# A change to a kernel

A Trainium2 kernel in Tile. Each change is traced through the code before it is run; then its result is given, and at the end why.

## The inputs

From the reference program:

~~~python
D_MODEL = 1024
BATCH = 1
SEQ = 512
DEPTH = 2
N_A = DEPTH // 2
N_B = DEPTH - N_A
N_HEADS = 16
HEAD_DIM = D_MODEL // N_HEADS
CONV_W = 31
FFN_DIM = 2816
FFN_CONV_W = 3
PLE_DIM = 256
Q_BLOCK = 128
LN_EPS = 1e-5
DN_ALPHA = (2.0 * DEPTH) ** 0.25
DN_BETA = (8.0 * DEPTH) ** -0.25
DEPTH_2 = 1
HEAD_DIM_2 = 64
ROPE_DIM = HEAD_DIM_2 // 4
ROPE_THETA = 500000.0
DIFF_HEADS = 4
DIFF_V_DIM = 2 * HEAD_DIM_2
NSA_HEADS = 8
NSA_KV_HEADS = 2
NSA_GROUP = NSA_HEADS // NSA_KV_HEADS
N_BRANCH = 3
CMP_BLOCK = 32
CMP_STRIDE = 16
CMP_HIDDEN = 4 * HEAD_DIM_2
SEL_BLOCK = 64
SEL_TOP_N = 16
WINDOW = 512
D_FF = 2816
SEL_Q_CHUNK = 64
MIX_WIDTH = DIFF_HEADS * DIFF_V_DIM + NSA_HEADS * HEAD_DIM_2
IN_SIZES = (DIFF_HEADS * 2 * HEAD_DIM_2, DIFF_HEADS * 2 * HEAD_DIM_2, DIFF_HEADS * DIFF_V_DIM,
            NSA_HEADS * HEAD_DIM_2) + (NSA_KV_HEADS * HEAD_DIM_2,) * 6 + (NSA_HEADS * N_BRANCH,)
IN_WIDTH = sum(IN_SIZES)
EPS = 1e-6
NEG_INF = -1e30
FORCE_SCORE = 1e9
def setup_inputs(seed=0):
    out = dict(first_inputs(seed))
    for name, value in second_inputs(seed + 1).items():
        if name != "x":
            out[name + "_2"] = value
    return out
def setup_inputs(seed=0):
    import zlib
    import numpy as np
    out = dict(_drawn_inputs(seed))
    spreads = {}
    factors = {'a_pw1_b': 4.302,
     'a_ln_g': 4.801,
     'a_ln_b': 4.452,
     'ffn_conv_b': 6.452,
     'lambda_k2_2': 40.875,
     'cmp_pe_k_2': 25.554,
     'a_pw2_b': 3.458}
    for name, (base, spread) in spreads.items():
        noise = np.random.default_rng([zlib.crc32(name.encode()), seed]).standard_normal(out[name].shape)
        drawn = base * np.exp(spread * noise) if base else spread * noise
        out[name] = jnp.asarray(drawn.astype(out[name].dtype))
    for name, factor in factors.items():
        out[name] = (out[name] * factor).astype(out[name].dtype)
    return out
~~~

## The kernel

This version passes the check below. Parts that the changes do not touch are left out, as marked.

~~~python
import math
from contextlib import ExitStack, contextmanager
import numpy as np
import concourse.bass as bass
import concourse.tile as tile
from concourse import mybir
from concourse.masks import make_identity
from concourse._compat import with_exitstack
F32 = mybir.dt.float32
F32R = mybir.dt.float32r
BF16 = mybir.dt.bfloat16
AF = mybir.ActivationFunctionType
OP = mybir.AluOpType
AX = mybir.AxisListType
P = 128
S = 512
D = 1024
F = 2816
ND = D // P
WCOLS = 4 * 264
# ... lines 21 to 26 stand in the diff
LN_EPS = 1e-5
EPS = 1e-6
A = (0, 256)
B = (256, 512)
FULL = (0, 512)
VEC = {}
def _vec_cols():
    at = 0
    for name, n in (
        ("pw1_b", 16), ("dw_w", ND * CONV_W), ("dw_b", ND), ("aln_g", ND), ("aln_b", ND),
        ("pw2_b", ND), ("mix_g0", ND), ("mix_g1", ND), ("mix_b0", ND), ("mix_b1", ND),
        ("fcw0", 3 * NF), ("fcw1", 3 * NF), ("fcb0", NF), ("fcb1", NF),
        ("ffn_g0", ND), ("ffn_g1", ND), ("ffn_b0", ND), ("ffn_b1", ND),
        ("f1pre", ND), ("f1post", ND), ("mpre", ND), ("mpost", ND), ("f2pre", ND), ("f2post", ND),
        ("subln", 1),
    ):
        VEC[name] = at
        at += n
    return at
NVEC = _vec_cols()
@with_exitstack
def body(ctx: ExitStack, tc: tile.TileContext, ins, outs, stop=99):
    nc = tc.nc
    PSUM = bass.MemoryType.PSUM
    cst = ctx.enter_context(tc.tile_pool(name="cst", bufs=1))
    wst = ctx.enter_context(tc.tile_pool(name="wst", bufs=3))
    wsp = ctx.enter_context(tc.tile_pool(name="wsp", bufs=NW))
    resp = ctx.enter_context(tc.tile_pool(name="res", bufs=1))
    tmp = ctx.enter_context(tc.tile_pool(name="tmp", bufs=2))
    class Pools:
        mm = z = zt = aux = more = nrm = None
        extra = turn = 0
    @contextmanager
    def banks(mm, aux, z=0, zt=0):
        with ExitStack() as es:
            for t, n in (("aux", aux), ("zt", zt), ("mm", mm), ("z", z)):
                if n:
                    setattr(Pools, t, es.enter_context(tc.tile_pool(name=f"ps_{t}", bufs=n, space=PSUM, reuse_waits="tile")))
            yield
    def bank(kind, name):
        return getattr(Pools, kind).tile([P, S], F32, name=name, tag=kind)
    @contextmanager
    def more_weights(n):
        with tc.tile_pool(name="wx", bufs=n, reuse_waits="tile") as Pools.more:
            Pools.extra, Pools.turn = n, 0
# ... lines 72 to 74 left out
    def dense():
        with banks(mm=6, aux=2), tc.tile_pool(name="nrm", bufs=2, reuse_waits="tile") as Pools.nrm:
            yield
    def sbuf(name):
        return tc.tile_pool(name=name, bufs=1, reuse_waits="tile")
    def mmps(name):
        return bank("mm", name)
    def zps(name):
        return bank("z", name)
    def auxps(name):
        return bank("aux", name)
    def wload(src, nk=8, eng=None, place=None):
# ... lines 87 to 89 left out
        if place:
            h, l = place
        else:
            pool = wsp if Pools.turn % (NW + Pools.extra) < NW else Pools.more
            Pools.turn += 1
            h = pool.tile([P, WCOLS], F32R, name="wh", tag="wh")
            l = pool.tile([P, WCOLS], F32R, name="wl", tag="wl")
        nc.scalar.activation(h[:, :n], w[:, :n], AF.Copy)
        (eng or nc.vector).tensor_sub(l[:, :n], w[:, :n], h[:, :n])
        return tuple(t[:, :n].rearrange("p (k b) -> p k b", k=nk) for t in (h, l))
    def gemm(acc, w, xs, c=FULL, k0=0, start=True, stop=True):
        h, l = w
        s = slice(*c)
# ... lines 103 to 107 left out
    def split(dst, src, c=FULL, eng=None):
        s = slice(*c)
        nc.scalar.activation(dst[0][:, s], src[:, s], AF.Copy)
        (eng or nc.vector).tensor_sub(dst[1][:, s], src[:, s], dst[0][:, s])
# ... lines 112 to 116 left out
    ident = cst.tile([P, P], F32, name="ident")
    make_identity(nc, ident)
# ... lines 119 to 130 left out
    def rstd_cols(var, out):
        nc.gpsimd.tensor_tensor(out, var, neghalf[:, :2], op=OP.pow)
    class LayerNorm:
        def __init__(self, ys, c):
            self.ys, self.c, self.s = ys, c, slice(*c)
# ... lines 136 to 145 left out
        def shift(self, y):
            if self.n == 0:
                yr = Pools.nrm.tile([P, 256], F32R, name="yr", tag="yr", bufs=1)
                nc.scalar.activation(yr, y, AF.Copy)
                cp = auxps("cshift")
                nc.tensor.matmul(cp[:, :256], ones_r, yr, start=True, stop=True)
                self.cs = Pools.nrm.tile([P, 256], F32, name="cs", tag="cs")
                nc.scalar.activation(self.cs, cp[:, :256], AF.Copy)
        def more(self, m, y):
            if self.n == 0:
                self.first = m
                nc.scalar.activation(self.s2, y, AF.Square)
            else:
                if self.n == 1:
                    nc.gpsimd.tensor_add(self.s1, self.ys[self.first][:, self.s], y)
# ... lines 161 to 166 left out
        def finish(self):
            tp = auxps("stat")
            for i in range(4):
                s = (self.s1, self.s2)[i // 2][:, i % 2 * P:(i % 2 + 1) * P]
                nc.tensor.matmul(tp[:, i:i + 1], s, inv[:, 1:2], start=i == 0, stop=i == 3, skip_group_check=True)
            mq = tmp.tile([P, 4], F32, name="mq", tag="mq")
            nc.vector.tensor_copy(mq, tp[:, :4])
            var = tmp.tile([P, 2], F32, name="var", tag="var")
            nc.vector.tensor_mul(var, mq[:, 0:2], mq[:, 0:2])
            nc.vector.scalar_tensor_tensor(var, mq[:, 2:4], LN_EPS, var, op0=OP.add, op1=OP.subtract)
            nc.vector.tensor_scalar_max(var, var, LN_EPS)
            rs = tmp.tile([P, 2], F32, name="rs", tag="rs")
            rstd_cols(var, rs)
            bp = auxps("bcast")
            for i in range(2):
                nc.tensor.transpose(bp[:, i * P:(i + 1) * P], mq[:, i:i + 1].to_broadcast([P, P]), ident)
            for i in range(2):
                nc.tensor.transpose(bp[:, (2 + i) * P:(3 + i) * P], rs[:, i:i + 1].to_broadcast([P, P]), ident)
            self.bc = tmp.tile([P, 2, 256], F32, name="bc", tag="bc")
            nc.scalar.activation(self.bc, bp.rearrange("p (a b) -> p a b", a=2), AF.Copy)
# ... lines 187 to 207 left out
    def rms_rows(s2, nb, i, bc):
        tp = auxps("stat")
        for j in range(nb):
            nc.tensor.matmul(tp[:, j:j + 1], s2[:, j * P:(j + 1) * P], inv[:, i:i + 1], start=j == 0, stop=j == nb - 1,
                             skip_group_check=True)
        st = tmp.tile([P, 4], F32, name="st", tag="st")
# ... lines 214 to 221 left out
    def rms_to_res(rn, g, after):
        bc = tmp.tile([P, 256], F32, name="rb", tag="bc")
# ... lines 224 to 229 left out
    class Rows:
        bc, by = None, None
# ... lines 232 to 236 left out
    def new_rows(c):
        if c is A:
            Rows.bc = resp.tile([P, S], F32, name="rows", tag="rows")
            Rows.by = {}
    def res_then_x(rn, g_post, g_pre):
        new_rows(rn.c)
        nx = RMSNorm(res, rn.c, nc.gpsimd)
# ... lines 244 to 248 left out
    def ln_then_x(ln, g, b, g_pre):
        new_rows(ln.c)
        ln.finish()
        nx = RMSNorm(res, ln.c, nc.gpsimd)
# ... lines 253 to 258 left out
    def tail(src, xs, evac, norm, after, nk=8, lag=8):
        na, nb = norm(A), norm(B)
        ws = {}
        for m in range(ND - lag):
            ps = mmps("pt")
# ... lines 264 to 267 left out
        for n, c in ((na, A), (nb, B)):
            for m in range(ND - lag, ND):
                if c is A:
                    ws[m] = wload(src(m), nk)
                ps = mmps("pt")
# ... lines 273 to 285 left out
    def conformer():
# ... lines 287 to 290 left out
        with more_weights(1), sbuf("conv") as cp:
            hp = [cp.tile([P, 30 + S], F32, name=f"hp{m}", tag=f"hp{m}") for m in range(ND)]
            ys = [cp.tile([P, S], F32, name=f"y{m}", tag=f"y{m}") for m in range(ND)]
            for m in range(ND):
                nc.gpsimd.memset(hp[m][:, :30], 0.0)
                pa, pg = mmps("pa"), mmps("pg")
# ... lines 297 to 302 left out
            def conv_pe(m, c, st=None):
                st = {} if st is None else st
                a0, a1 = c
                if st:
                    hh, hl, ds = st["h"]
                else:
                    hh, hl, ds = st["h"] = conv_pe_parts(m)
# ... lines 310 to 318 left out
            def conv_pe_parts(m):
                hh = cp.tile([P, 30 + S], F32R, name="hh", tag="hh", bufs=2)
                hl = cp.tile([P, 30 + S], F32R, name="hl", tag="hl", bufs=2)
# ... lines 322 to 378 left out
    def conformer_out():
        def evac(m, ps, c):
# ... lines 381 to 384 left out
    def ffn(i, after):
        with ExitStack() as es:
# ... lines 387 to 418 left out
                             fp.tile([P, S], F32R, name="hl", tag="hl", bufs=10))
# ... lines 420 to 427 left out
            for m in range(ND):
                pg, pp = mmps("pg"), mmps("pp")
# ... lines 430 to 435 left out
            def evac(m, ps, c):
# ... lines 437 to 439 left out
            for k0, k1 in ((0, 6), (6, 14)):
# ... lines 441 to 443 left out
                for m in range(ND):
                    po = mmps("po")
# ... lines 446 to 452 left out
    def sticks():
        with more_weights(2), sbuf("att") as ap:
# ... lines 455 to 463 left out
            os_ = res
# ... lines 465 to 469 left out
            def project(m, cs=(FULL,), st=None):
                st = {} if st is None else st
                for c in cs:
# ... lines 473 to 475 left out
                        qk[m] = [(ap.tile([P, S], F32R, name="ah", tag=f"{t}h", bufs=3),
                                  ap.tile([P, S], F32R, name="al", tag=f"{t}l", bufs=3)) for t in "qk"]
                    for i in range(2):
                        ps = mmps("pqk")
                        gemm(ps, st["w"][i], xs, c)
                        h, l = qk[m][i]
                        sc = 0.125 if i == 0 else 1.0
# ... lines 483 to 488 left out
            def values(m, jjs=(0, 1), st=None):
# ... lines 490 to 493 left out
                for jj in jjs:
                    pv = mmps("pv")
                    for j2 in range(2):
                        j = 2 * jj + j2
                        js = slice(j * P, (j + 1) * P)
# ... lines 499 to 506 left out
                    dst = vv[m][:, 2 * jj:2 * jj + 2]
# ... lines 508 to 512 left out
            def att_tile(n):
                return ap.tile([P, S], F32R, name=n, tag=n, bufs=8)
            UNITS = (((2, 0, 256),), ((1, 0, 128), (3, 384, 384)), ((0, 0, 0),))
            WIDTH = (256, 512, 512)
            def head(m, b):
                rows = slice(64 * b, 64 * b + 64)
                (qh, ql), (kh, kl) = ((h[rows], l[rows]) for h, l in qk[m])
                zs, Ls = [], {}
                for u, n in zip(UNITS, WIDTH):
                    z = zps("z")
                    for j, at, q0 in u:
                        js = slice(j * P, (j + 1) * P)
                        o = z[:, at:at + S - q0]
                        nc.tensor.matmul(o, kh[:, js], qh[:, q0:], start=at == 0, stop=False, skip_group_check=True)
                        nc.tensor.matmul(o, kh[:, js], ql[:, q0:], start=False, stop=False, skip_group_check=True)
                        nc.tensor.matmul(o, kl[:, js], qh[:, q0:], start=False, stop=True, skip_group_check=True)
                    zs.append(z)
                    e = tmp.tile([P, S], F32, name="e", tag="sg")
                    nc.scalar.activation(e[:, :n], z[:, :n], AF.Abs)
                    nc.scalar.activation(e[:, :n], e[:, :n], AF.Exp, scale=-1.0)
                    nc.scalar.activation(e[:, :n], e[:, :n], AF.Ln, bias=1.0)
                    nc.vector.scalar_tensor_tensor(e[:, :n], z[:, :n], 0.0, e[:, :n], op0=OP.max, op1=OP.add)
                    for j, at, q0 in u:
                        keep_later(e[:, at:at + P])
# ... lines 537 to 539 left out
                    for j, at, q0 in u:
                        Ls[j] = (lh, ll, at, q0)
                pav = auxps("pav")
                nmm = 0
                for u, n, z in zip(UNITS, WIDTH, zs):
                    for j, at, q0 in u:
                        for j2 in range(3, j - 1, -1):
                            lh, ll, at2, q2 = Ls[j2]
                            w = tri if j2 == j else ones
                            o = z[:, at + q2 - q0:at + S - q0]
                            for l in (lh, ll):
                                nc.tensor.matmul(o, w, l[:, at2:at2 + S - q2], start=False, stop=True, skip_group_check=True)
                    a = tmp.tile([P, S], F32, name="a", tag="ct")
                    nc.scalar.activation(a[:, :n], z[:, :n], AF.Exp)
                    for j, at, q0 in u:
                        keep_later(a[:, at:at + P])
                    ah, al = att_tile("ath"), att_tile("atl")
                    nc.vector.tensor_copy(ah[:, :n], a[:, :n])
                    nc.vector.tensor_sub(al[:, :n], a[:, :n], ah[:, :n])
                    for j, at, q0 in u:
                        w = vv[m][:, j, m % 2, 128 * b:128 * b + 128]
                        for t in (ah, al):
                            nc.tensor.matmul(pav[:, q0:], w, t[:, at:at + S - q0], start=nmm == 0, stop=nmm == 7,
                                             skip_group_check=True)
                            nmm += 1
                other = tmp.tile([P, S], F32, name="other", tag="bc")
                orow = slice(64 - 64 * b, 128 - 64 * b)
                nc.scalar.activation(other[rows], pav[orow], AF.Copy)
                nc.vector.tensor_add(os_[m][rows], pav[rows], other[rows])
            st = [project(0, (A,)), project(1, (A,)), values(0, (0,))]
            project(0, (B,), st[0])
            project(1, (B,), st[1])
            values(0, (1,), st[2])
            for m in range(ND):
                with tc.high_priority(offset=PRIO):
                    for b in range(2):
                        head(m, b)
# ... lines 577 to 580 left out
            for m in range(ND):
                x = tmp.tile([P, S], F32, name="x", tag="ct")
                nc.vector.tensor_add(x, xs[m][0], xs[m][1])
                split(xs[m], os_[m])
                nc.scalar.activation(res[m], x, AF.Copy, scale=ALPHA)
    def sticks_out(after):
        def evac(m, ps, c):
            c = slice(*c)
            nc.vector.tensor_add(res[m][:, c], res[m][:, c], ps[:, c])
        tail(lambda m: ins["wo"][m], xs, evac, lambda c: LayerNorm(res, c), after)
    def swiglu(n, after):
        with ExitStack() as es:
# ... lines 593 to 595 left out
            def up(f, c=FULL, st=None):
                st = {} if st is None else st
                s = slice(*c)
                if not st:
                    st["w"] = wload(ins[f"{n}_gate"][f]), wload(ins[f"{n}_up"][f])
                    hs[f] = (fp.tile([P, S], F32R, name="hh", tag="hh", bufs=9),
                             fp.tile([P, S], F32R, name="hl", tag="hl", bufs=9))
                pg, pu = mmps("pg"), mmps("pu")
                gemm(pg, st["w"][0], xs, c)
                gemm(pu, st["w"][1], xs, c)
                ct = tmp.tile([P, S], F32, name="ct", tag="ct")[:, :c[1] - c[0]]
                nc.vector.tensor_mul(ct, pg[:, s], Rows.bc[:, s])
                nc.scalar.activation(ct, ct, AF.Silu)
                nc.gpsimd.tensor_mul(ct, ct, Rows.bc[:, s])
                nc.vector.tensor_mul(ct, ct, pu[:, s])
                nc.scalar.activation(hs[f][0][:, s], ct, AF.Copy)
                nc.vector.tensor_sub(hs[f][1][:, s], ct, hs[f][0][:, s])
                return st
            st = [up(f, A) for f in range(HEAD)]
            for f in range(HEAD):
                up(f, B, st[f])
            f = HEAD
            for k0, k1 in ((0, 6), (6, 14)):
# ... lines 619 to 621 left out
                for m in range(ND):
                    po = mmps("po")
                    gemm(po, wload(ins[f"{n}_down"][m][:, k0:k1], k1 - k0), [hs[k] for k in range(k0, k1)])
                    if k0 == 0:
                        nc.scalar.activation(acc[m], po, AF.Copy)
                    else:
                        nc.vector.tensor_add(acc[m], acc[m], po)
# ... lines 629 to 631 left out
            def evac(m, ps, c):
                c = slice(*c)
                nc.vector.tensor_add(acc[m][:, c], acc[m][:, c], ps[:, c])
            tail(lambda m: ins[f"{n}_down"][m][:, 14:22], [hs[k] for k in range(14, 22)], evac,
                 lambda c: RMSNorm(acc, c), after)
    def mixer():
        with sbuf("mix") as mp:
            os_ = [mp.tile([P, S], F32, name=f"o{m}", tag=f"o{m}") for m in range(ND)]
            rope = mp.tile([P, 2, S], F32, name="rope")
            nc.sync.dma_start(rope, ins["rope"])
            for s in (slice(*A), slice(*B)):
                nc.vector.tensor_mul(rope[:, :, s], rope[:, :, s], Rows.bc[:, s].unsqueeze(1).to_broadcast([P, 2, 256]))
            swapf = tmp.tile([P, P], F32, name="swapf", tag="ct")
            nc.sync.dma_start(swapf, ins["swap"])
            swap = mp.tile([P, P], F32R, name="swap")
            nc.scalar.activation(swap, swapf, AF.Copy)
            cmaskf = tmp.tile([P, 2, 4, 32], F32, name="cmaskf", tag="sg")
            nc.sync.dma_start(cmaskf, ins["cmask"])
            cmask = mp.tile([P, 2, 4, 32], BF16, name="cmask")
            nc.vector.tensor_copy(cmask, cmaskf)
            identb = mp.tile([P, P], BF16, name="identb")
            nc.vector.tensor_copy(identb, ident)
            negf = tmp.tile([P, P], F32, name="negf", tag="bc")
            nc.gpsimd.memset(negf, 0.0)
            nc.gpsimd.affine_select(out=negf, in_=negf, pattern=[[-1, P]], compare_op=OP.is_ge, fill=-1e30,
                                    base=0, channel_multiplier=1)
            negb = mp.tile([P, P], BF16, name="negb")
            nc.vector.tensor_copy(negb, negf)
            lam4 = mp.tile([64, 4], F32, name="lam4")
            nc.sync.dma_start(lam4, ins["lam"])
            lamp = mp.tile([64, 2], F32, name="lamp")
            nc.vector.tensor_mul(lamp, lam4[:, 0:2], lam4[:, 2:4])
            ones64 = tmp.tile([64, P], F32, name="ones64", tag="bc")
            nc.gpsimd.memset(ones64, 1.0)
            pl = auxps("pl")
            nc.tensor.matmul(pl[:, :2], ones64, lamp, start=True, stop=True)
            lame = mp.tile([P, 2], F32, name="lame")
            nc.scalar.activation(lame, pl[:, :2], AF.Exp)
            nlam = mp.tile([P, 1], F32, name="nlam")
            nc.vector.tensor_sub(nlam, lame[:, 1:2], lame[:, 0:1])
# ... lines 672 to 689 stand in the diff
                u = tmp.tile([P, S], F32, name="u", tag="sg")[:, :n]
# ... lines 691 to 711 stand in the diff
                        wh, wl = (w[:, k % 4, :] for w in ws[k // 4])
                        xh, xl = xs[k]
                        nc.tensor.matmul(o, xh[:, t], wh, start=k == 0, stop=False)
# ... lines 715 to 783 stand in the diff
                vh, vl = st["v"]
# ... lines 785 to 801 stand in the diff
                hs = slice(h % 2 * P, (h % 2 + 1) * P)
                for j, q0, ah, al in turned(p0):
                    for w, a in ((vhl["v"][0], ah), (vhl["v"][0], al), (vhl["v"][1], ah)):
                        nc.tensor.matmul(pav[:, q0:], w[:, j, hs], a, start=n == 0, stop=n == 11,
                                         skip_group_check=True)
                        n += 1
                o = os_[h]
                nc.scalar.activation(o, pav, AF.Copy)
                sq = tmp.tile([P, S], F32, name="osq", tag="ct")
                nc.scalar.activation(sq, o, AF.Square)
                bc = tmp.tile([P, S], F32, name="obc", tag="bc")
                rms_rows(sq, 4, 0, bc)
# ... lines 814 to 824 stand in the diff
                ps = feat(12 + i, None)
                xp = wst.tile([P, WCOLS], F32, name="xp", tag="w")[:, :528].rearrange("p (g n) -> p g n", g=2)
                nc.gpsimd.memset(xp[:, :, 256:264], 0.0)
                xr = tmp.tile([P, S], F32, name="xr", tag="ct")
                nc.vector.tensor_mul(xr, ps, Rows.bc)
                for g in range(2):
                    src = xr[64 * g:64 * g + 64].rearrange("p (n two) -> p two n", two=2)
                    for par in range(2):
                        nc.scalar.activation(xp[64 * par:64 * par + 64, g, :256], src[:, par], AF.Copy)
# ... lines 834 to 840 stand in the diff
                    nc.scalar.activation(hl[:, :, 0], st, AF.Copy)
                    nc.vector.tensor_sub(hl[:, :, 1], st, hl[:, :, 0])
                    wh, wl = wload(ins["cw1"][i, k0 // 4], 4)
                    for k in range(4):
                        lhs = hl[:, k].rearrange("p a b -> p (a b)")
                        nc.tensor.matmul(ph[:, :256], lhs, wh[:, k], start=k0 + k == 0, stop=False)
                        nc.tensor.matmul(ph[:, :256], lhs, wl[:, k], start=False, stop=k0 + k == 15)
                hid = tmp.tile([P, 256], F32, name="hid", tag="ct")
# ... lines 849 to 855 stand in the diff
                for f in range(2):
                    if i == 0:
                        nc.tensor.matmul(po[:, :64], w2[:, f], ge[:, f], start=f == 0, stop=f == 1)
                    else:
                        nc.tensor.matmul(po[:64, :64], ge[:, f], w2[:, f, :64], start=f == 0, stop=f == 1)
                if i == 0:
                    kf = tmp.tile([P, 64], F32, name="kf", tag="ge", bufs=1)
                    nc.gpsimd.memset(kf, 0.0)
                    for g in range(2):
                        nc.scalar.activation(kf[64 * g:64 * g + 64, 32 * g:32 * g + 32],
                                             po[64 * g:64 * g + 64, 32 * g:32 * g + 32], AF.Copy)
                    nc.scalar.activation(kcd[0], kf, AF.Copy)
                    nc.vector.tensor_sub(kcd[1], kf, kcd[0])
                else:
                    for g in range(2):
                        rw = slice(32 * g, 32 * g + 32)
# ... lines 872 to 877 stand in the diff
                    for b, t in enumerate((vs, vw)):
                        for g, h0 in ((0, 0), (1, 64)):
                            src = pv[:, b * P + g * 64:b * P + g * 64 + 64]
                            hi, lo = t[:, j, g, h0:h0 + 64], t[:, j, g, 64 - h0:128 - h0]
# ... lines 882 to 888 stand in the diff
                for i in range(4):
                    qsl = slice(i * P, (i + 1) * P)
                    o = zc[:, i * 64:i * 64 + 64]
                    nc.tensor.matmul(o, q[0][:, qsl], kcd[0], start=i == 0, stop=False, skip_group_check=True)
                    nc.tensor.matmul(o, q[0][:, qsl], kcd[1], start=False, stop=False, skip_group_check=True)
                    nc.tensor.matmul(o, q[1][:, qsl], kcd[0], start=False, stop=True, skip_group_check=True)
                sc = tmp.tile([P, 4, 2, 32], F32, name="sc", tag="sg")
                flat = sc.rearrange("p i g c -> p (i g) c")
                nc.vector.tensor_add(sc, zc[:, :256].rearrange("p (i g c) -> p i g c", i=4, g=2),
                                     cmask[:, 0].unsqueeze(2).to_broadcast([P, 4, 2, 32]))
# ... lines 899 to 905 stand in the diff
                nc.vector.tensor_scalar_max(sm, sm, 0.5)
                nc.vector.reciprocal(sm, sm)
# ... lines 908 to 964 stand in the diff
            v1 = diff_v(1)
            t3 = diff_qk(3)
            first(diff, 2, t2, v1)
# ... lines 968 to 984 stand in the diff
                return
            for m in range(ND):
                split(xs[m], os_[m])
    def mixer_out(after):
        with sbuf("mixo") as mp:
            acc = [mp.tile([P, S], F32, name=f"acc{m}", tag=f"acc{m}") for m in range(ND)]
            def evac(m, ps, c):
                c = slice(*c)
                nc.scalar.activation(acc[m][:, c], ps[:, c], AF.Copy)
            tail(lambda m: ins["wout"][m], xs, evac, lambda c: RMSNorm(acc, c), after)
    def store(rn):
        rms_to_res(rn, "f2post", lambda m: nc.sync.dma_start(outs["out"][m][:, rn.s], res[m][:, rn.s]))
    with dense():
        conformer()
        with more_weights(4):
            conformer_out()
            if stop <= 1:
                return dump()
# ... lines 1003 to 1005 left out
    with banks(mm=2, aux=2, z=4):
# ... lines 1007 to 1017 left out
    with banks(mm=2, aux=1, z=3, zt=2):
# ... lines 1019 to 1037 left out
def layout(a):
# ... lines 1039 to 1045 left out
    for _, src, how in VECS:
# ... lines 1047 to 1054 left out
    o["vec"] = np.ascontiguousarray(np.concatenate(cols, axis=1))
# ... lines 1056 to 1065 left out
    for n, src in (("f1", "ff1"), ("f2", "ff2")):
        for t in ("gate", "up", "down"):
            o[f"{n}_{t}"] = blocks(a[f"{src}_w_{t}_2"][0])
    w = a["w_in_2"][0]
    dq, dk, dv, nq, kc, vc, ks, vs, kw, vw, gl = np.split(
        w, np.cumsum([512, 512, 512, 512, 128, 128, 128, 128, 128, 128]), axis=1)
    nq = nq.reshape(D, 2, 4, 64).transpose(0, 2, 1, 3).reshape(D, 512)
    o["win"] = blocks(np.concatenate([dq, dk, nq, kc, vc, ks, kw], axis=1))
    gl = gl.reshape(D, 8, 3)
    tok = [np.concatenate([x, gl[:, :, i]], axis=1)
           for i, x in enumerate((dv[:, :256], dv[:, 256:], np.concatenate([vs, vw], axis=1)))]
    o["wtok"] = np.ascontiguousarray(np.stack(tok).reshape(3, 2, 4, P, 264).transpose(0, 1, 3, 2, 4))
    wo = a["w_out_2"][0]
    o["wout"] = blocks(np.concatenate(
        [wo[:512], wo[512:].reshape(2, 4, 64, D).transpose(1, 0, 2, 3).reshape(512, D)], axis=0))
    o["lam"] = np.ascontiguousarray(np.concatenate(
        [a[f"lambda_{n}_2"] for n in ("q1", "q2", "k1", "k2")], axis=0).T)
    o["pe"] = np.ascontiguousarray(np.stack(
        [a[f"cmp_pe_{n}_2"][0].reshape(16, P).T for n in "kv"], axis=1))
# ... lines 1085 to 1103 left out
    o["cmask"] = np.ascontiguousarray(np.stack(
        [np.where(valid, 0.0, -1e30), np.where(valid, 1.0, 0.0)], axis=1).astype(np.float32))
    return o
def kernel(**inputs):
# ... lines 1108 to 1111 left out
    ins = {
        k: nc.dram_tensor(f"in_{k}_dram", x.shape, mybir.dt.from_np(x.dtype), kind="ExternalInput").ap()
        for k, x in arrays.items()
    }
    outs = {"out": nc.dram_tensor("out_0_dram", (ND, P, S), F32, kind="ExternalOutput").ap()}
# ... lines 1117 to 1121 left out
~~~

## The check

Each version is built for the chip and then run in the instruction-level simulator with its race detector on. The run must end, and the outputs must be finite and agree with the reference within bounds. A version can fail by a data race, a semaphore race, a deadlock, NaN or inf, wrong values, a read of memory that it has not written, or a refusal by the build. The simulator fills memory that was never written with NaN and refuses most reads of bytes that still belong to an earlier tile. Tile gives a tile its slot at its first write; tiles of one tag take their slots in the order in which the code first writes them, while other ready work may be reordered; a deadlock over slots is found when the kernel is built. The race detector takes semaphore waits and drains, with what follows from them, as order. Queue order serves between TensorE's matmuls and transposes, except in the row-tile case below; on another engine it does not order a compute instruction's write after an earlier compute instruction's read, whatever the distance. It also counts as data races, when nothing orders them, two engines on one PSUM bank and 32-partition quadrant, reads included; two matmuls from different row tiles of one tiling mode into one bank and quadrant; and two Pool instructions in which different Q7 cores both read or both write the same 16 partitions, the cores being counted from each operand's start partition. A wait on an engine's compute instruction covers its earlier compute instructions. Most reads of SBUF or PSUM bytes last written under another tensor's name are refused, padding included.

## Change 1, to the kernel above

~~~diff
--- before.py
+++ after.py
@@ -21,6 +21,8 @@
 NW = 4
 HEAD = 4
 PRIO = 600
+SCALE = 0.125
+ON_POOL = (0, 1, 2)
 NF = F // P
 CONV_W = 31
 ALPHA = 4.0 ** 0.25
@@ -672,18 +674,17 @@
             nc.vector.tensor_scalar_sub(nlam, nlam, 0.2)
             sub8 = mp.tile([P, 1], F32, name="sub8")
             nc.vector.tensor_scalar_mul(sub8, v("subln"), 0.8)
-            glraw = mp.tile([P, 4, 3, 8], F32, name="glraw")
             gates = mp.tile([P, 4, 3, 8], F32, name="gates")
             def pair(h, l, bufs):
                 return (mp.tile([P, S], F32R, name=h, tag=h, bufs=bufs),
                         mp.tile([P, S], F32R, name=l, tag=l, bufs=bufs))
-            def rotate(ps, dst, c):
+            def rotate(ps, dst, c, sc, kind):
                 s = slice(*c)
                 n = c[1] - c[0]
-                rh, rl = (t[:, :n] for t in pair("ah", "al", 4))
+                rh, rl = (t[:, s] for t in dst)
                 nc.scalar.activation(rh, ps[:, s], AF.Copy)
                 nc.vector.tensor_sub(rl, ps[:, s], rh)
-                pp = zps("pp")
+                pp = bank(kind, "pp")
                 nc.tensor.matmul(pp[:, :n], swap, rh, start=True, stop=False)
                 nc.tensor.matmul(pp[:, :n], swap, rl, start=False, stop=True)
                 t = tmp.tile([P, S], F32, name="t", tag="ct")[:, :n]
@@ -691,21 +692,24 @@
                 nc.vector.tensor_mul(t, ps[:, s], rope[:, 0, s])
                 nc.vector.tensor_mul(u, pp[:, :n], rope[:, 1, s])
                 nc.gpsimd.tensor_add(t, t, u)
-                nc.scalar.activation(dst[0][:, s], t, AF.Copy)
-                nc.vector.tensor_sub(dst[1][:, s], t, dst[0][:, s])
-            def feat(i, dst, c=FULL, st=None):
+                nc.scalar.activation(dst[0][:, s], t, AF.Copy, scale=sc)
+                if sc == 1.0:
+                    nc.vector.tensor_sub(dst[1][:, s], t, dst[0][:, s])
+                else:
+                    nc.vector.scalar_tensor_tensor(dst[1][:, s], t, sc, dst[0][:, s], op0=OP.mult, op1=OP.subtract)
+            def feat(i, dst, c=FULL, st=None, sc=1.0, kind="mm"):
                 st = {} if st is None else st
                 if not st:
                     st["w"] = wload(ins["win"][i])
-                ps = mmps("pf")
+                ps = bank(kind, "pf")
                 gemm(ps, st["w"], xs, c)
                 if dst is not None:
-                    rotate(ps, dst, c)
+                    rotate(ps, dst, c, sc, kind)
                 return ps
-            def rows(i, evac, js=range(4), ws=None, spare=None):
+            def rows(i, evac, js=range(4), ws=None, spare=None, kind="mm"):
                 ws = ws or [wload(ins["wtok"][i, h], 4, place=spare and spare[h]) for h in range(2)]
                 for j in js:
-                    pv = mmps("pv")
+                    pv = bank(kind, "pv")
                     t = slice(j * P, (j + 1) * P)
                     o = pv[:, :264]
                     for k in range(ND):
@@ -715,69 +719,86 @@
                         nc.tensor.matmul(o, xh[:, t], wl, start=False, stop=False)
                         nc.tensor.matmul(o, xl[:, t], wh, start=False, stop=k == ND - 1)
                     r = Rows.by[A if j < 2 else B][:, j % 2:j % 2 + 1]
-                    nc.scalar.activation(glraw[:, j, i], pv[:, 256:264], AF.Copy, scale=r)
+                    nc.scalar.activation(gates[:, j, i], pv[:, 256:264], AF.Copy, scale=r)
                     evac(j, pv, r)
                 return ws
-            QUNITS = (((3, 0, 0),), ((2, 0, 1), (0, 384, 2)), ((1, 0, 3),))
-            UNITS = (((0, 0, 0),), ((1, 0, 128), (3, 384, 384)), ((2, 0, 256),))
-            KWIDTH = (512, 512, 256)
+            QUNITS = (((3, 0),), ((2, 0),), ((1, 0), (0, 256)))
+            QWIDTH = (512, 384, 384)
+            UNITS = (((0, 0, 0),), ((1, 0, 128),), ((3, 0, 256), (2, 256, 256)))
+            KWIDTH = (512, 384, 512)
+            last_keys = [pair(f"zh{i}", f"zl{i}", 1) for i in range(2)]
+            for p in last_keys:
+                for t in p:
+                    nc.gpsimd.memset(t[:, :P].bitcast(F32), 0.0)
+            turn = [0]
             def softmax(q, k, rw):
                 (qh, ql), (kh, kl) = ((h[rw], l[rw]) for h, l in (q, k))
                 mx = tmp.tile([P, 4], F32, name="mx", tag="mx", bufs=4)
                 sm = tmp.tile([P, 4], F32, name="sm", tag="sm", bufs=4)
                 full, b0 = mp.tile([P, 2 * S + 256], F32, name="p", tag="p", bufs=3), 0
                 ps_ = []
-                for u in QUNITS:
+                for u, n in zip(QUNITS, QWIDTH):
                     z = zps("z")
-                    for i, at, _ in u:
-                        w = (i + 1) * P
-                        qs = slice(i * P, w)
+                    for i, at in u:
+                        w = max((i + 1) * P, 256)
+                        qs = slice(i * P, (i + 1) * P)
                         o = z[:, at:at + w]
                         nc.tensor.matmul(o, qh[:, qs], kh[:, :w], start=at == 0, stop=False, skip_group_check=True)
                         nc.tensor.matmul(o, qh[:, qs], kl[:, :w], start=False, stop=False, skip_group_check=True)
                         nc.tensor.matmul(o, ql[:, qs], kh[:, :w], start=False, stop=False, skip_group_check=True)
-                        nc.tensor.matmul(z[:, at + w - P:at + w], identb, negb, start=False, stop=True,
+                        nc.tensor.matmul(z[:, at + i * P:at + (i + 1) * P], identb, negb, start=False, stop=True,
                                          skip_group_check=True)
-                    for i, at, c in u:
-                        nc.vector.tensor_reduce(mx[:, c:c + 1], z[:, at:at + (i + 1) * P], axis=AX.X, op=OP.max)
-                    c0, c1 = u[0][2], u[-1][2] + 1
-                    nc.vector.tensor_scalar_mul(mx[:, c0:c1], mx[:, c0:c1], -0.125)
-                    p = full[:, b0:min(b0 + S, 2 * S + 256)]
-                    b0 += S
-                    for i, at, c in u:
-                        w = (i + 1) * P
-                        nc.scalar.activation(p[:, at:at + w], z[:, at:at + w], AF.Exp, bias=mx[:, c:c + 1],
-                                             scale=0.125, accum_out=sm[:, c:c + 1])
+                    p = full[:, b0:b0 + n]
+                    b0 += n
+                    for i, at in u:
+                        nc.vector.tensor_reduce(mx[:, i:i + 1], z[:, at:at + (i + 1) * P], axis=AX.X, op=OP.max, negate=True)
+                    for i, at in u:
+                        w = slice(at, at + (i + 1) * P)
+                        nc.scalar.activation(p[:, w], z[:, w], AF.Exp, bias=mx[:, i:i + 1], accum_out=sm[:, i:i + 1])
                     ps_.append(p)
                 rc = tmp.tile([P, 4], F32, name="rc", tag="rc", bufs=4)
                 nc.vector.reciprocal(rc, sm)
                 return ps_, rc
-            def turned(ps_, kind="zt"):
-                place = {i: (p, at) for u, p in zip(QUNITS, ps_) for i, at, _ in u}
+            def scaled(p, r):
+                for u, pp in zip(QUNITS, p):
+                    for i, at in u:
+                        w = pp[:, at:at + (i + 1) * P]
+                        if i in ON_POOL:
+                            nc.gpsimd.tensor_mul(w, w, r[:, i:i + 1].to_broadcast([P, (i + 1) * P]))
+                        else:
+                            nc.vector.tensor_scalar_mul(w, w, r[:, i:i + 1])
+            def turned(ps_):
+                place = {i: (p, at) for u, p in zip(QUNITS, ps_) for i, at in u}
                 for u, n in zip(UNITS, KWIDTH):
-                    zt = bank(kind, "zt")
+                    zt = bank("zt", "zt")
                     for j, at, q0 in u:
                         for i in range(j, 4):
                             p, pa = place[i]
-                            nc.tensor.transpose(zt[:, at + (i - j) * P:at + (i - j + 1) * P],
-                                                p[:, pa + j * P:pa + (j + 1) * P], ident)
-                    ah, al = pair("ah", "al", 4)
-                    nc.scalar.activation(ah[:, :n], zt[:, :n], AF.Copy)
-                    nc.vector.tensor_sub(al[:, :n], zt[:, :n], ah[:, :n])
+                            to = at + i * P - q0
+                            nc.tensor.transpose(zt[:, to:to + P], p[:, pa + j * P:pa + (j + 1) * P], ident)
+                    if len(u) > 1:
+                        ah, al = last_keys[turn[0] % 2]
+                        turn[0] += 1
+                        w = slice(P, n)
+                    else:
+                        ah, al = pair("ah", "al", 3)
+                        w = slice(0, n)
+                    nc.scalar.activation(ah[:, w], zt[:, w], AF.Copy)
+                    nc.vector.tensor_sub(al[:, w], zt[:, w], ah[:, w])
                     for j, at, q0 in u:
                         yield j, q0, ah[:, at:at + S - q0], al[:, at:at + S - q0]
-            def diff_qk(h, c=FULL, st=None):
+            def diff_qk(h, c=FULL, st=None, kind="mm"):
                 st = {} if st is None else st
                 for i, t in enumerate("qk"):
                     if t not in st:
                         st[t] = pair(f"{t}h", f"{t}l", 2)
                         st[i] = {}
-                    feat(4 * i + h, st[t], c, st[i])
+                    feat(4 * i + h, st[t], c, st[i], SCALE if t == "q" else 1.0, kind)
                 return st
             def vpair():
                 return tuple(mp.tile([P, WCOLS], F32R, name=n, tag=n, bufs=2)[:, :4 * 256].rearrange("p (j d) -> p j d", j=4)
                              for n in ("vh", "vl"))
-            def diff_v(i, js=range(4), st=None, spare=None):
+            def diff_v(i, js=range(4), st=None, spare=None, kind="mm"):
                 st = {} if st is None else st
                 if not st:
                     st["v"] = vpair()
@@ -785,17 +806,17 @@
                 def evac(j, pv, r):
                     nc.scalar.activation(vh[:, j], pv[:, :256], AF.Copy, scale=r)
                     nc.vector.scalar_tensor_tensor(vl[:, j], pv[:, :256], r, vh[:, j], op0=OP.mult, op1=OP.subtract)
-                st["w"] = rows(i, evac, js, st.get("w"), spare)
+                st["w"] = rows(i, evac, js, st.get("w"), spare, kind)
                 return st
             def diff(h, t, vhl):
                 p0, r0 = softmax(t["q"], t["k"], slice(0, 64))
                 p1, r1 = softmax(t["q"], t["k"], slice(64, 128))
                 nc.vector.tensor_scalar_mul(r1, r1, nlam)
+                scaled(p1, r1)
                 for u, a, b in zip(QUNITS, p0, p1):
-                    for i, at, c in u:
+                    for i, at in u:
                         s = slice(at, at + (i + 1) * P)
-                        nc.vector.tensor_scalar_mul(b[:, s], b[:, s], r1[:, c:c + 1])
-                        nc.vector.scalar_tensor_tensor(a[:, s], a[:, s], r0[:, c:c + 1], b[:, s],
+                        nc.vector.scalar_tensor_tensor(a[:, s], a[:, s], r0[:, i:i + 1], b[:, s],
                                                        op0=OP.mult, op1=OP.add)
                 pav = auxps("pav")
                 n = 0
@@ -814,11 +835,9 @@
                 nc.vector.tensor_mul(o, o, bc)
                 nc.vector.tensor_scalar_mul(o, o, sub8)
             kcd = [mp.tile([P, 64], F32R, name=f"kcd{i}", tag=f"kcd{i}") for i in range(2)]
-            vcd = mp.tile([64, P], F32R, name="vcd")
+            vcd = mp.tile([P, P], F32R, name="vcd")
             pe = mp.tile([P, 2, 16], F32, name="pe")
             nc.sync.dma_start(pe, ins["pe"])
-            fold = mp.tile([P, 64], F32, name="fold")
-            nc.vector.tensor_add(fold, ident[:, 0:64], ident[:, 64:128])
             def compress(i):
                 w2 = tmp.tile([P, 2, P], F32, name="w2", tag="w2", bufs=1)
                 nc.sync.dma_start(w2, ins["cw2"][i])
@@ -834,7 +853,7 @@
                 ph = zps("ph")
                 for k0 in range(0, 16, 4):
                     st = tmp.tile([P, 4, 64], F32, name="st", tag="sg")
-                    hl = mp.tile([P, 4, 2, 64], F32R, name="sthl", tag="ah", bufs=4)
+                    hl = mp.tile([P, 4, 2, 64], F32R, name="sthl", tag="ah", bufs=3)
                     for k in range(4):
                         nc.vector.tensor_scalar(st[:, k].rearrange("p (g c) -> p g c", g=2),
                                                 xp[:, :, k0 + k:k0 + k + 249:8], pe[:, i, k0 + k:k0 + k + 1], None, op0=OP.add)
@@ -849,7 +868,9 @@
                 nc.scalar.activation(hid, ph[:, :256], AF.Copy)
                 pf = auxps("pf")
                 for f in range(2):
-                    nc.tensor.matmul(pf[:, f * 64:f * 64 + 64], hid[:, f * P:(f + 1) * P], fold, start=True, stop=True)
+                    for h in range(2):
+                        nc.tensor.matmul(pf[:, f * 64:f * 64 + 64], hid[:, f * P:(f + 1) * P],
+                                         ident[:, h * 64:h * 64 + 64], start=h == 0, stop=h == 1)
                 ge = tmp.tile([P, 2, 64], F32, name="ge", tag="ge", bufs=1)
                 nc.scalar.activation(ge, pf[:, :P].rearrange("p (f c) -> p f c", f=2), AF.Gelu_apprx_tanh)
                 po = auxps("po")
@@ -872,6 +893,7 @@
                         h0 = 64 * g
                         nc.scalar.activation(vcd[rw, h0:h0 + 64], po[rw, :64], AF.Copy)
                         nc.vector.tensor_sub(vcd[rw, 64 - h0:128 - h0], po[rw, :64], vcd[rw, h0:h0 + 64])
+                    nc.scalar.activation(vcd[64:], vcd[:64], AF.Copy)
             def nsa_v():
                 vs, vw = (t.rearrange("p j (g d) -> p j g d", g=2) for t in vpair())
                 def evac(j, pv, r):
@@ -882,7 +904,7 @@
                             nc.scalar.activation(hi, src, AF.Copy, scale=r)
                             nc.vector.scalar_tensor_tensor(lo, src, r, hi, op0=OP.mult, op1=OP.subtract)
                 rows(2, evac)
-                nc.scalar.activation(gates, glraw, AF.Sigmoid)
+                nc.scalar.activation(gates, gates, AF.Sigmoid)
                 return vs, vw
             def compressed(q, t):
                 zc = zps("zc")
@@ -899,7 +921,7 @@
                 mx = tmp.tile([P, 8], F32, name="cmx", tag="cmx")
                 nc.vector.tensor_reduce(mx, flat, axis=AX.X, op=OP.max)
                 nc.vector.tensor_sub(flat, flat, mx.unsqueeze(2).to_broadcast([P, 8, 32]))
-                nc.scalar.activation(flat, flat, AF.Exp, scale=0.125)
+                nc.scalar.activation(flat, flat, AF.Exp)
                 nc.vector.tensor_mul(sc, sc, cmask[:, 1].unsqueeze(2).to_broadcast([P, 4, 2, 32]))
                 sm = tmp.tile([P, 8], F32, name="csm", tag="csm")
                 nc.vector.tensor_reduce(sm, flat, axis=AX.X, op=OP.add)
@@ -908,57 +930,51 @@
                 nc.vector.tensor_mul(sm.rearrange("p (i g) -> p i g", g=2), sm.rearrange("p (i g) -> p i g", g=2),
                                      gates[:, :, 0, t:t + 5:4])
                 nc.vector.tensor_mul(flat, flat, sm.unsqueeze(2).to_broadcast([P, 8, 32]))
-                zt = zps("zt")
+                zt = bank("zt", "zt")
                 for i in range(4):
                     nc.tensor.transpose(zt[:64, i * P:(i + 1) * P], sc[:, i].rearrange("p a b -> p (a b)"), ident)
-                pc = (mp.tile([64, S], F32R, name="pch", tag="pch"), mp.tile([64, S], F32R, name="pcl", tag="pcl"))
-                nc.scalar.activation(pc[0], zt[:64], AF.Copy)
-                nc.vector.tensor_sub(pc[1], zt[:64], pc[0])
+                pc = mp.tile([P, S], F32R, name="pc", tag="pc", bufs=2)
+                nc.scalar.activation(pc[:64], zt[:64], AF.Copy)
+                nc.vector.tensor_sub(pc[64:], zt[:64], pc[:64])
                 return pc
-            def nsa(t, q, ks, kw, vs, vw):
-                pc = compressed(q, t)
-                for g in range(2):
-                    rw = slice(64 * g, 64 * g + 64)
-                    cr = slice(g * 32, g * 32 + 32)
-                    pav = auxps("pav")
-                    n = 0
-                    for a in pc:
-                        nc.tensor.matmul(pav, vcd[cr], a[cr], start=n == 0, stop=False, skip_group_check=True)
-                        n += 1
-                    for br, k, vt in ((1, ks, vs), (2, kw, vw)):
-                        p, r = softmax(q, k, rw)
-                        head = t + 4 * g
-                        for u, pp in zip(QUNITS, p):
-                            for i, at, c in u:
-                                nc.vector.tensor_mul(r[:, c:c + 1], r[:, c:c + 1], gates[:, i, br, head:head + 1])
-                                w = slice(at, at + (i + 1) * P)
-                                nc.vector.tensor_scalar_mul(pp[:, w], pp[:, w], r[:, c:c + 1])
-                        for j, q0, ah, al in turned(p):
-                            for a in (ah, al):
-                                nc.tensor.matmul(pav[:, q0:], vt[:, j, g], a, start=False, stop=n == 17,
-                                                 skip_group_check=True)
-                                n += 1
-                    other = tmp.tile([P, S], F32, name="other", tag="bc")
-                    orow = slice(64 - 64 * g, 128 - 64 * g)
-                    nc.scalar.activation(other[rw], pav[orow], AF.Copy)
-                    nc.vector.tensor_add(os_[4 + t][rw], pav[rw], other[rw])
+            def nsa(t, g, q, pc, ks, kw, vs, vw):
+                rw = slice(64 * g, 64 * g + 64)
+                pav = auxps("pav")
+                n = 0
+                for h in range(2):
+                    cr = slice(64 * h + 32 * g, 64 * h + 32 * g + 32)
+                    nc.tensor.matmul(pav, vcd[cr], pc[cr], start=n == 0, stop=False, skip_group_check=True)
+                    n += 1
+                for br, k, vt in ((1, ks, vs), (2, kw, vw)):
+                    p, r = softmax(q, k, rw)
+                    nc.vector.tensor_mul(r, r, gates[:, :, br, t + 4 * g])
+                    scaled(p, r)
+                    for j, q0, ah, al in turned(p):
+                        for a in (ah, al):
+                            nc.tensor.matmul(pav[:, q0:], vt[:, j, g], a, start=False, stop=n == 17,
+                                             skip_group_check=True)
+                            n += 1
+                other = tmp.tile([P, S], F32, name="other", tag="bc")
+                orow = slice(64 - 64 * g, 128 - 64 * g)
+                nc.scalar.activation(other[rw], pav[orow], AF.Copy)
+                nc.vector.tensor_add(os_[4 + t][rw], pav[rw], other[rw])
             def first(f, *a):
                 with tc.high_priority(offset=PRIO):
-                    f(*a)
+                    return f(*a)
             def key(i):
                 k = pair("kh", "kl", 2)
                 feat(i, k)
                 return k
             def query(t):
                 q = pair("qh", "ql", 2)
-                feat(8 + t, q)
+                feat(8 + t, q, sc=SCALE)
                 return q
             spare = (tuple(mp.tile([P, WCOLS], F32R, name=n, tag=n, bufs=2) for n in ("vh", "vl")),
                      tuple(mp.tile([P, 2 * S + 256], F32R, name="p", tag="p", bufs=3) for _ in range(2)))
-            t0, v0, t1 = diff_qk(0, A), diff_v(0, (0, 1), spare=spare), diff_qk(1, A)
-            diff_qk(0, B, t0)
-            diff_v(0, (2, 3), v0)
-            diff_qk(1, B, t1)
+            t0, v0, t1 = diff_qk(0, A, kind="zt"), diff_v(0, (0, 1), spare=spare, kind="z"), diff_qk(1, A, kind="zt")
+            diff_qk(0, B, t0, kind="zt")
+            diff_v(0, (2, 3), v0, kind="z")
+            diff_qk(1, B, t1, kind="zt")
             first(diff, 0, t0, v0)
             t2 = diff_qk(2)
             first(diff, 1, t1, v0)
@@ -968,17 +984,19 @@
             vs, vw = nsa_v()
             compress(0)
             ks = key(14)
-            q0 = query(0)
+            q = {0: query(0)}
             first(diff, 3, t3, v1)
             compress(1)
             kw = key(15)
-            q1 = query(1)
-            first(nsa, 0, q0, ks, kw, vs, vw)
-            q2 = query(2)
-            first(nsa, 1, q1, ks, kw, vs, vw)
-            q3 = query(3)
-            first(nsa, 2, q2, ks, kw, vs, vw)
-            first(nsa, 3, q3, ks, kw, vs, vw)
+            pc = first(compressed, q[0], 0)
+            q[1] = query(1)
+            for t in range(4):
+                first(nsa, t, 0, q[t], pc, ks, kw, vs, vw)
+                nx = first(compressed, q[t + 1], t + 1) if t < 3 else None
+                first(nsa, t, 1, q[t], pc, ks, kw, vs, vw)
+                pc = nx
+                if t < 2:
+                    q[t + 2] = query(t + 2)
             if stop == 5.5:
                 for m in range(ND):
                     nc.scalar.activation(res[m], os_[m], AF.Copy)
~~~

### Trace

1. Hunks, in order.
- Constants `SCALE`, `ON_POOL`.
- `rotate`: `glraw` goes; the scratch halves now live in `dst`; `pp` comes from `bank(kind, ...)`; the scale goes into the final split.
- `feat`, `rows`: a `kind` argument; raw gates go straight into `gates`.
- Units: new `QUNITS`, `QWIDTH`, `UNITS`, `KWIDTH`; zero-padded `last_keys` (`zh*`, `zl*`).
- `softmax`: minimum width 256, `negate=True`, columns indexed by i. New `scaled`. `turned`: new offsets, tag `ah` at 3 slots.
- `diff_qk`, `diff_v`, `diff`: kind, scale, `scaled`.
- `vcd` becomes [128,128]; `fold` goes.
- `compress`: `sthl` at 3 slots, two-step fold, copy into `vcd[64:]`.
- `nsa_v`: in-place Sigmoid. `compressed`: `zt` bank, one `pc` tile of 128 rows, 2 slots.
- `nsa`: one g per call, compressed matmuls at `64 * h + 32 * g`.
- Order of calls at the end.

2. `rotate`. ScalarE writes `rh`, VectorE writes `rl`, both inside `dst`; two `swap` matmuls read them; later `dst[0][:, s]` is overwritten with `t*sc`. Could the overwrite pass the matmul's read? The overwrite reads `t`, which depends on `u`, which reads `pp`, the output of both matmuls, so data dependence orders it. With `sc` 0.125, the low half is `t*sc - hi`, correct, and a power of two loses nothing.

3. Banks. `banks(mm=2, aux=1, z=3, zt=2)` totals 8. With kind `zt`, `ps` takes slot 0 and `pp` slot 1. The next `feat` writes a new `ps`, which needs slot 0 released; its last reader is `nc.vector.tensor_mul(t, ps[:, s], ...)`, which needs nothing from the later tile. No cycle. `rows` with kind `z` holds one slot at a time.

4. `softmax`. Widths: i=3 is 512, i=2 is 384; i=1 and i=0 are 256 each in one bank at 0 and 256. The first matmul at 0 has start and clears the whole bank's bits; the columns at 256 have clear bits, so the start=False matmul overwrites, then the next two add. Mask block: `z[:, at + i*P ...]`, for i=0 columns 256..383, for i=1 columns 128..255. The max and Exp read only (i+1)*128 columns, so the unmasked extra of i=0 is unread. `p` slices: 512+384+384 = 1280 = 2*512+256, exactly the tile. For unit 3, i=0 sits at 256..383 inside 384. With the scale in q, `bias` = minus max and no scale gives the same exponent.

5. `turned`. Unit (0,0,0): to = i*128, four blocks. Unit (1,0,128): to = 0, 128, 256, n=384. Last unit: j=3, q0=256 gives to=128; j=2 gives 256 and 384. Columns 128..511 of `zt` are filled and `w = slice(P, n)` copies just those. Are columns 0..127 of `last_keys` written? `nc.gpsimd.memset(t[:, :P].bitcast(F32), 0.0)` on the same four tiles does it, once, and no later write touches them. j=3 reads `ah[:, 0:256]` into `pav[:, 256:]`: zeros for query block 2, the real block for query 3. Reuse every second call is a write after a read of a tracked tile, ordered by Tile's access history.

6. Counts. `diff`: 4 j times 3 matmuls = 12, stop at 11. `nsa`: 2 + 2 branches * 4 j * 2 = 18, stop at 17. Both agree.

7. `scaled`. Pool multiplies SBUF by an SBUF broadcast, in place, both F32 from partition 0: each Q7 core works on its own 16 partitions. No PSUM operand. `r` holds nlam or the gate already, each written by VectorE, so a semaphore carries it. The multiplication `r * gates[:, :, br, t + 4*g]` has shapes [128,4] and [128,4] with column i for query block i, matching the new mx order.

8. `gates`. Twelve slices [j, i] are written by `rows` over i=0,1,2 and j=0..3 before the in-place Sigmoid in `nsa_v`, since v0, v1 and `rows(2, ...)` precede it. Fully written.

9. `compress`. Fold: ident columns 0..63 then 64..127 accumulate into `pf[:, f*64:...]`, K=128 both times. f=1's start clears bits only after f=0 is complete, so data stays. `vcd[64:]` copies 64 rows already fully written for both g: columns h0 and 64-h0 cover 0..127.

10. `compressed`. `zt[:64]` gets four transposes; `pc[:64]` by ScalarE, `pc[64:]` by VectorE as zt minus pc[:64]. One PSUM input and one SBUF input, legal. Lifetimes: pc for t+1 is made between the two `nsa` calls of t, 2 slots suffice. q[t+2] comes after `nsa(t, 1)`, so its slot's readers precede it in code order; q[3] is made at t=1 and read at t=2.

11. The compressed matmuls in `nsa`: `cr = slice(64 * h + 32 * g, ...)` and `nc.tensor.matmul(pav, vcd[cr], pc[cr], start=n == 0, stop=False, ...)`. For g=0: h=0 takes rows 0..31, h=1 rows 64..95. For g=1: 32..63 and 96..127. Starts 0/32/64/96 are legal row positions. Both write all of `pav`: 128 partitions, 512 columns, one bank, all four quadrants. Do two matmuls from different row tiles meet there unordered? In the old code `cr = slice(g * 32, g * 32 + 32)` was used for both halves, so the pair shared one row tile. Now both are 32-row tiles in the same mode, at different rows. The Trainium skill's PSUM page says different row tiles may not access one bank at the same time and that software must synchronise them; the matmul in the second row group can run concurrently.

12. Does any wait separate the pair? The second reads `pc[64:]`, written by VectorE after ScalarE's `pc[:64]`; waiting for VectorE says nothing about the first matmul, which itself only waits on ScalarE and the release of the `pav` slot. Nothing between them reads `pav`. Tile gives two TensorE instructions queue order only, which is not enough across row tiles. So the pair is unordered in each of the eight `nsa` calls.

13. Other row-tile neighbours. In `softmax`, rows `rw` are the same for all K=64 matmuls of one z tile, and the mask matmul is K=128, another mode. The following `pav` matmuls are K=128 too. Nothing further of this kind. Space: `fold` (256 B per partition), `glraw` (384 B), one slot each of `ah`/`al` (4 KiB) and the old pch/pcl (4 KiB) go; four `last_keys` tiles (8 KiB) and two `pc` slots (4 KiB) come. Net growth is about 3.4 KiB; the total cannot be formed from the printed lines.

14. Weighing. Arithmetic, lifetimes, banks and slots trace through. The one fault is the pair of compressed-branch matmuls from row tiles 32g and 64+32g into one `pav` bank, present on every schedule. A space refusal would come earlier but nothing printed shows it. Forecast: the race detector reports a PSUM data race between two matmuls.

Verdict before the run: it fails with a data race (chance of passing: 7 in 100).

### Result

The version failed with a data race.

~~~text
PsumBankConflict: PSUM bank conflict (core 0): PE WRITE(pav_17900) and the earlier PE WRITE(pav_17900) both use PSUM bank 0, partitions 0-31, and nothing orders them: the earlier instruction is PE instruction #10677 and engine PE is only synchronized with PE instructions through #10671. PSUM collision: two Tensor Engine matmuls from different row tiles (stationary operands at SBUF partitions 0 and 64, tiling mode 32x128) write the same PSUM bank quadrant (partitions 0-127 and 0-127) without ordering. The PE array runs different row tiles of one tiling mode concurrently; on trn2 this is NRT error 1004 (PSUM_COLLISION) at 4 or more fp32 columns per matmul and silently wrong sums at 1-2 columns.
Prior Instruction I-17901 :  PE Matmult wait:S[Activation_49]>=1484 out=[dt.float32@pav_17900_set:[[512, 128], [1, 512]]] in=[dt.float32r@pc_17852_set:[[512, 32], [1, 512]], dt.float32r@vcd_15957_set:[[128, 32], [1, 128]]] start_tensor_calc=True stop_tensor_calc=False tile_size=(32, 128) tile_position=(0, 0) 
Current Instruction I-17902 :  PE Matmult wait:S[DVE_49]>=1985 out=[dt.float32@pav_17900_set:[[512, 128], [1, 512]]] in=[dt.float32r@pc_17852_set+32768:[[512, 32], [1, 512]], dt.float32r@vcd_15957_set+8192:[[128, 32], [1, 128]]] start_tensor_calc=False stop_tensor_calc=False tile_size=(32, 128) tile_position=(64, 0) 
~~~

## Trying a fix

Steps 11 and 12 found it: #10677 and I-17902 are the `h` pair of `nsa`, at partitions 0 and 64, so `g` is 0. The repair places each group's halves in adjacent rows, so one K=64 matmul replaces each pair without extra space.

~~~diff
--- before.py
+++ after.py
@@ -892,7 +892,8 @@
                         rw = slice(32 * g, 32 * g + 32)
                         h0 = 64 * g
-                        nc.scalar.activation(vcd[rw, h0:h0 + 64], po[rw, :64], AF.Copy)
-                        nc.vector.tensor_sub(vcd[rw, 64 - h0:128 - h0], po[rw, :64], vcd[rw, h0:h0 + 64])
-                    nc.scalar.activation(vcd[64:], vcd[:64], AF.Copy)
+                        top, low = slice(h0, h0 + 32), slice(h0 + 32, h0 + 64)
+                        nc.scalar.activation(vcd[top, h0:h0 + 64], po[rw, :64], AF.Copy)
+                        nc.vector.tensor_sub(vcd[top, 64 - h0:128 - h0], po[rw, :64], vcd[top, h0:h0 + 64])
+                        nc.scalar.activation(vcd[low], vcd[top], AF.Copy)
             def nsa_v():
                 vs, vw = (t.rearrange("p j (g d) -> p j g d", g=2) for t in vpair())
@@ -935,6 +936,9 @@
                     nc.tensor.transpose(zt[:64, i * P:(i + 1) * P], sc[:, i].rearrange("p a b -> p (a b)"), ident)
                 pc = mp.tile([P, S], F32R, name="pc", tag="pc", bufs=2)
-                nc.scalar.activation(pc[:64], zt[:64], AF.Copy)
-                nc.vector.tensor_sub(pc[64:], zt[:64], pc[:64])
+                for g in range(2):
+                    src = zt[32 * g:32 * g + 32]
+                    top, low = pc[64 * g:64 * g + 32], pc[64 * g + 32:64 * g + 64]
+                    nc.scalar.activation(top, src, AF.Copy)
+                    nc.vector.tensor_sub(low, src, top)
                 return pc
             def nsa(t, g, q, pc, ks, kw, vs, vw):
@@ -942,8 +946,5 @@
                 pav = auxps("pav")
                 n = 0
-                for h in range(2):
-                    cr = slice(64 * h + 32 * g, 64 * h + 32 * g + 32)
-                    nc.tensor.matmul(pav, vcd[cr], pc[cr], start=n == 0, stop=False, skip_group_check=True)
-                    n += 1
+                nc.tensor.matmul(pav, vcd[rw], pc[rw], start=True, stop=False, skip_group_check=True)
                 for br, k, vt in ((1, ks, vs), (2, kw, vw)):
                     p, r = softmax(q, k, rw)
@@ -952,5 +953,5 @@
                     for j, q0, ah, al in turned(p):
                         for a in (ah, al):
-                            nc.tensor.matmul(pav[:, q0:], vt[:, j, g], a, start=False, stop=n == 17,
+                            nc.tensor.matmul(pav[:, q0:], vt[:, j, g], a, start=False, stop=n == 15,
                                              skip_group_check=True)
                             n += 1
~~~

One 64-row matmul starts each `pav`, so no partner in another row tile remains; the next group waits for the slot's readers. Sixteen matmuls follow, ending at n 15, and no tile grows. The new risk is that for g=1 VectorE reads PSUM from partition 32 and SBUF from 64, which the SBUF-pair rule does not forbid. A second fault may have been hidden behind the first, but passing is likelier. Chance of passing: 80 in 100.

The patched version passed the check.

The run confirms that the merged matmul removes the unordered pair and that the row layout keeps the values right; the patched version was not run on a chip. This cures the fault. It gives up the single 64-row copy and subtraction in `compressed` for one of each per group. The forecast's "starts each `pav`" holds in `nsa`; in `diff`, a 128-row matmul starts it.

## Why change 1 failed

The deciding rule comes from the Trainium skill's PSUM page: different row tiles may not write one bank at the same time, and software must order them. The kernel before the change used `vcd[cr], a[cr]` with the same `cr` for both halves, so one row tile protected the pair.

A run on the chip can be hit as well, where the two matmuls overlap: the page reports error 1004 for such writes at 4 or more fp32 columns.

The trace in hindsight. Steps 11 and 12 decided it, and both hold. Recounting gives 8 banks, 1280 columns of `p`, 12 and 18 matmuls, eight `nsa` calls and 3456 bytes of net growth, all as traced. Step 13's space total rested on lines left out; the failing version got past the build, which settles that doubt. That run stopped at the pair, so it left the later values open; the patched version ran to the end with values within bounds and showed no second fault.

To carry over. When a change lets matmuls of one tiling mode write one PSUM bank and quadrant from different row tiles, as stacking operand halves on different partitions did here, check that the later one waits on something that follows the earlier one's completion, since TensorE queue order does not order different row tiles. A wait on another producer is not enough: I-17902 waits on VectorE, and that wait does not cover I-17901.
